# A change to a kernel

A Trainium2 kernel in raw Bass. Each change is traced through the code before it is run; then its result is given, and at the end why.

## The inputs

From the reference program:

~~~python
D_MODEL = 1024
BATCH = 1
SEQ = 512
DEPTH = 2
HEAD_DIM = 64
ROPE_THETA = 10000.0
RMS_EPS = 1e-6
Q_BLOCK = 128
NEG_INF = -1e30
FORCE = 1e30
POOL_WINDOWS = (2, 4, 8, 16)
POOL_GROUPS = len(POOL_WINDOWS)
POOL_GROUP_DIM = D_MODEL // 16
POOL_DIM = POOL_GROUPS * POOL_GROUP_DIM
POOL_MAXW = max(POOL_WINDOWS)
NSA_HEADS = D_MODEL // 128
NSA_KV_GROUPS = 2
NSA_HPG = NSA_HEADS // NSA_KV_GROUPS
NSA_DIM = NSA_HEADS * HEAD_DIM
NSA_KV_DIM = NSA_KV_GROUPS * HEAD_DIM
CMP_BLOCK = 32
CMP_STRIDE = 16
CMP_HIDDEN = 256
SEL_BLOCK = 64
SEL_COUNT = 16
WINDOW = 512
MOBA_HEADS = 4
MOBA_DIM = MOBA_HEADS * HEAD_DIM
MOBA_BLOCK = 256
MOBA_TOPK = 3
D_FF = ((8 * D_MODEL + 3 * 256 - 1) // (3 * 256)) * 256
IN_SIZES = (POOL_DIM, NSA_DIM, 6 * NSA_KV_DIM, 3 * NSA_HEADS, 3 * MOBA_DIM, 3 * D_MODEL)
IN_COLS = sum(IN_SIZES)
kernel_name = "hybrid_pool_nsa_moba_block"
_drawn_inputs = setup_inputs
def setup_inputs(seed: int = 0) -> dict:
    key = jax.random.key(seed)
    ks = jax.random.split(key, 20)
    f32 = jnp.float32
    def nrm(k, shape, s):
        return jax.random.normal(k, shape, f32) * s
    return {
        "x": nrm(ks[0], (BATCH, SEQ, D_MODEL), 1.0),
        "attn_norm": 1.0 + nrm(ks[1], (DEPTH, D_MODEL), 0.05),
        "w_in": nrm(ks[2], (DEPTH, D_MODEL, IN_COLS), D_MODEL ** -0.5),
        "b_in": nrm(ks[3], (DEPTH, IN_COLS), 0.02),
        "pool_w": nrm(ks[4], (DEPTH, POOL_GROUPS, POOL_GROUP_DIM, POOL_GROUP_DIM), POOL_GROUP_DIM ** -0.5),
        "pool_scale": 1.0 + nrm(ks[5], (DEPTH, POOL_DIM), 0.05),
        "cmp_pos": nrm(ks[6], (DEPTH, 2, CMP_BLOCK, HEAD_DIM), 0.1),
        "cmp_w1": nrm(ks[7], (DEPTH, 2, CMP_BLOCK * HEAD_DIM, CMP_HIDDEN), (CMP_BLOCK * HEAD_DIM) ** -0.5),
        "cmp_b1": nrm(ks[8], (DEPTH, 2, CMP_HIDDEN), 0.02),
        "cmp_w2": nrm(ks[9], (DEPTH, 2, CMP_HIDDEN, HEAD_DIM), CMP_HIDDEN ** -0.5),
        "cmp_b2": nrm(ks[10], (DEPTH, 2, HEAD_DIM), 0.02),
        "w_br_pool": nrm(ks[11], (DEPTH, POOL_DIM, D_MODEL), POOL_DIM ** -0.5),
        "w_br_nsa": nrm(ks[12], (DEPTH, NSA_DIM, D_MODEL), NSA_DIM ** -0.5),
        "w_br_moba": nrm(ks[13], (DEPTH, MOBA_DIM, D_MODEL), MOBA_DIM ** -0.5),
        "w_out": nrm(ks[14], (DEPTH, D_MODEL, D_MODEL), D_MODEL ** -0.5),
        "ffn_norm": 1.0 + nrm(ks[15], (DEPTH, D_MODEL), 0.05),
        "w_gate": nrm(ks[16], (DEPTH, D_MODEL, D_FF), D_MODEL ** -0.5),
        "w_up": nrm(ks[17], (DEPTH, D_MODEL, D_FF), D_MODEL ** -0.5),
        "w_down": nrm(ks[18], (DEPTH, D_FF, D_MODEL), D_FF ** -0.5),
        "final_norm": 1.0 + nrm(ks[19], (D_MODEL,), 0.05),
    }
def setup_inputs(seed=0):
    import zlib
    import numpy as np
    out = dict(_drawn_inputs(seed))
    spreads = {}
    factors = {'cmp_pos': 2.688, 'cmp_b1': 8.0, 'cmp_b2': 7.329}
    for name, (base, spread) in spreads.items():
        noise = np.random.default_rng([zlib.crc32(name.encode()), seed]).standard_normal(out[name].shape)
        drawn = base * np.exp(spread * noise) if base else spread * noise
        out[name] = __import__('jax').numpy.asarray(drawn.astype(out[name].dtype))
    for name, factor in factors.items():
        out[name] = (out[name] * factor).astype(out[name].dtype)
    return out
~~~

## The kernel

This version passes the check below. Parts that the changes do not touch are left out, as marked.

~~~python
from contextlib import ExitStack
import concourse.bass as bass
from concourse import mybir
ALU = mybir.AluOpType
ACT = mybir.ActivationFunctionType
AX = mybir.AxisListType
F32 = mybir.dt.float32
F32R = mybir.dt.float32r
BF16 = mybir.dt.bfloat16
ds = bass.ds
P = 128
D = 1024
S = 512
LAYERS = 2
DK = D // P
QT = S // P
HD = 64
# ... lines 18 to 23 left out
NCMP = (S - 32) // CMP_STRIDE + 1
# ... lines 25 to 28 left out
RING = 4
C_F1, C_MIX, C_AT, C_BR, C_OUT, C_GU, C_DN, NCH = 0, 18, 30, 50, 58, 66, 110, 132
# ... lines 31 to 44 left out
K_ID, K_ONE, K_COS, K_SIN, K_CM0, K_CM1, K_INV, K_INVW, NK = 0, 128, 256, 768, 1280, 1408, 1536, 1568, 1570
POOL_SQ = 6
DVE_LINKS, POOL_LINKS = 58, 30
def trunk(nc, xT, weights, vectors, small, hidden_bias, consts, causal, final_norm, out):
    KB = 1024
    base = 16640
    at = {}
    def place(name, shape, dt, offset):
        at[name] = offset
        return nc.alloc_sbuf_tensor_at(name, shape, dt, offset=base + offset)
# ... lines 55 to 74 left out
    qs = place("qs", [P, 6, S], F32, 128 * KB)
    ks = place("ks", [P, 4, S], F32, 140 * KB)
    vs = place("vs", [P, QT, 4, P], F32, 148 * KB)
    o_all = qs
    pcT = place("pcT", [P, 2, S], F32, 112 * KB)
# ... lines 80 to 86 stand in the diff
    cmp_s = place("cmp_s", [P, QT, 8, NC_PAD], F32, 156 * KB)
    cmp_p = place("cmp_p", [P, QT, 8, NC_PAD], F32, 160 * KB)
# ... lines 89 to 93 left out
    vt = place("vt", [P, 2, S], F32, 180 * KB)
    hid = place("hid", [P, 3, 256], F32, 96 * KB)
# ... lines 96 to 104 stand in the diff
    f_s = place("f_s", [P, 2, S], F32, 172 * KB)
    f_u = place("f_u", [P, 2, S], F32, 176 * KB)
    f_a = place("f_a", [P, 2, S], F32, 180 * KB)
    rstd = place("rstd", [P, S], F32, 184 * KB)
# ... lines 109 to 114 stand in the diff
    ng_hi = place("ng_hi", [P, DK * NG], F32R, o); o += 4 * 192
    ng_lo = place("ng_lo", [P, DK * NG], F32R, o); o += 4 * 192
    k16 = place("k16", [P, 2, P], BF16, o); o += 512
    gt = place("gt", [P, QT, GT_W], F32, o); o += 4 * QT * GT_W
# ... lines 119 to 122 left out
    row_sum = place("row_sum", [P, 4, 3, QT], F32, o); o += 192
# ... lines 124 to 128 left out
    ident = kon[:, K_ID:K_ID + P]
    ones = kon[:, K_ONE:K_ONE + P]
    cos = kon[:, K_COS:K_COS + S]
    sin = kon[:, K_SIN:K_SIN + S]
    cm_neg = kon[:, K_CM0:K_CM0 + QT * NC_PAD].rearrange("p (q n) -> p q n", q=QT)
    cm_one = kon[:, K_CM1:K_CM1 + QT * NC_PAD].rearrange("p (q n) -> p q n", q=QT)
    assert o_end <= nc.sbuf_usable_end, o_end - nc.sbuf_usable_end
    with ExitStack() as ctx:
        def sem(name):
            return ctx.enter_context(nc.semaphore(name))
        bank = [ctx.enter_context(nc.psum_tensor(f"bank{b}", [P, S], F32)) for b in range(8)]
        const_in = sem("const_in")
# ... lines 141 to 195 left out
        cpt_done = sem("cpt_done")
# ... lines 197 to 203 stand in the diff
        at_scale = sem("at_scale")
# ... lines 205 to 207 left out
        at_pv = sem("at_pv")
# ... lines 209 to 233 left out
        class Chain:
# ... lines 235 to 244 left out
            def leave(self):
                base, k, n, step, first = self.outer
                assert self.k - k == step - first * step, (self.s, self.k - k)
# ... lines 248 to 250 left out
        def flat_rows(dram, i):
            return dram[ds(i, 1)].rearrange("a p n -> p (a n)")
        def settle(eng):
            eng.sem_inc(passed, 1)
        def flat(ap):
            return ap.rearrange("p a s -> p (a s)")
        block = ctx.enter_context(nc.Block())
        @block.sync
        def _(sp):
            sp.dma_start(x[:, 0:2, :], xT[:, 0:2, :]).then_inc(x_first, 16)
            with sp.Fori(0, LAYERS) as l:
                sp.wait_ge(h_ready, 16 * l + 1)
                sp.dma_start(vec[:], flat_rows(vectors, l)).then_inc(small_in, 16)
                def loads(first, n):
                    with sp.Fori(0, n // RING) as i:
                        for j in range(RING):
                            slot = (first + j) % RING
                            sp.wait_ge(w_used, NCH * l + RING * i + (first + j + 1))
                            sp.dma_start(w_raw[:, slot, :], flat_rows(weights, NCH * l + RING * i + (first + j))
                                         ).then_inc(raw_in[slot], 16)
                def stack_tokens(kv):
                    if kv == 0:
                        sp.wait_ge(roped, 11 * l + 1)
                    else:
                        sp.wait_ge(y_done, NLIN * l + 2)
                        sp.wait_ge(cb_ready, 2 * l + 1)
                    for g in range(2):
                        src = cmp_src[HD * g:HD * g + HD, kv, :]
                        sp.dma_start(cmp_x[0:HD, g, :], src).then_inc(cx_in, 16)
                        sp.dma_start(cmp_x[HD:P, g, 0:S - 1], src[:, 1:S]).then_inc(cx_in, 16)
                def load_one(c, i=None):
# ... lines 282 to 303 stand in the diff
                loads(16, 4)
                stack_tokens(1)
                loads(20, 4)
                loads(24, 8)
# ... lines 308 to 322 stand in the diff
                sp.wait_ge(fin_done, n + 1)
                sp.dma_start(out[:, n, :], x[:, n, :]).then_inc(stored, 16)
            sp.wait_ge(stored, 16 * DK)
        @block.tensor
        def _(pe):
            pe.sem_inc(w_used, RING)
            pe.sem_inc(ms_done, 1)
# ... lines 330 to 336 stand in the diff
                return nc.tensor.matmul(dst, top, lo, start=False, stop=last, skip_group_check=skip)
            def column_tile(slot, dst, hi, lo, k0=0, k1=DK, each=None):
                for k in range(k0, k1):
                    if each is not None:
                        each(k)
                    mm = split_product(dst, w_top[:, slot, k * P:k * P + P], w_rem[:, slot, k * P:k * P + P],
# ... lines 343 to 349 left out
            with pe.Fori(0, LAYERS) as l:
                def turn_v(n):
# ... lines 352 to 354 left out
                    for t in range(QT):
# ... lines 356 to 374 left out
                def hidden_chunk(c, kv, q):
                    pe.wait_ge(w_ready, NCH * l + c + 1)
                    for jj in range(4):
                        top, rem = (w[:, c % RING, jj * 256:jj * 256 + 256] for w in (w_top, w_rem))
                        hi, lo = (b[:, kv, 4 * q + jj, :] for b in (cmp_bhi, cmp_blo))
                        dst = bank[7 - kv][0:2 * NCMP, 0:256]
# ... lines 381 to 392 left out
                for m, kind in enumerate(MIX):
# ... lines 394 to 427 left out
                    if m == K_END + 2:
                        pe.wait_ge(kc_ready, l + 1)
                        pe.wait_ge(roped, 11 * l + 11)
                        for qt in range(QT):
                            for h in range(8):
                                half = HD * (h % 2)
# ... lines 434 to 438 left out
                def gate_steps(i, t):
                    j, k0 = t // 4, 2 * (t % 4)
                    c = C_AT + j
# ... lines 442 to 454 left out
                for g in range(2):
                    for a in range(4):
                        for m in range(2):
                            mm = nc.tensor.matmul(bank[6][32 * a:32 * a + NCMP, g * HD:g * HD + HD],
                                                  hidT[:, 1, (m * 2 + g) * NCMP:(m * 2 + g + 1) * NCMP],
                                                  sw[:, W_2V + m * HD:W_2V + m * HD + HD], start=m == 0, stop=m == 1)
                mm.then_inc(vc_done, 1)
                pe.wait_ge(cp_ready, l + 1)
                for quad in range(2):
                    for qt in range(QT):
                        mm = nc.tensor.transpose(
                            bank[5 - quad][:, qt * P:qt * P + P],
                            cmp_p[:, qt, 4 * quad:4 * quad + 4, :].rearrange("p h n -> p (h n)"), ident)
# ... lines 468 to 471 left out
                for pair in range(4):
                    half = HD * (pair % 2)
# ... lines 474 to 487 stand in the diff
                    pe.wait_ge(at_exp, 80 * l + 16 * i + (t + 1 + 2))
# ... lines 489 to 492 left out
                    mm.then_inc(at_t, 1)
# ... lines 494 to 499 stand in the diff
                            pe.wait_ge(at_o, 6 * l + i + 1)
                        if h == 3 and last:
                            pe.wait_ge(at_o, 6 * l + 6)
                    for kt in range(qt + 1):
                        mm = nc.tensor.matmul(bank[4 + h % 2][:, qt * HD:qt * HD + HD], pT[:, t % 2, kt, :],
                                              st_v[:, h // 2, kt, HD * (h % 2):HD * (h % 2) + HD],
                                              start=kt == 0, stop=kt == qt)
                    mm.then_inc(at_pv, 1)
                def pair_out(i, dst, branches):
                    pe.wait_ge(at_scale, 20 * l + 4 * i + (2 * branches[-1] + 2 + 2))
                    pe.wait_ge(at_o, 6 * l + i + 1)
                    for qt in range(QT):
                        for s in branches:
                            mm = nc.tensor.matmul(dst[:, qt * P:qt * P + P], o_row[:, s, qt, :], ident,
                                                  start=s == branches[0], stop=s == branches[-1])
                    mm.then_inc(ot_done, 1)
# ... lines 516 to 522 stand in the diff
                            pe.wait_ge(co_ready, l + 1)
                        turn_probs(i, t)
                        if t >= 1:
                            tile_out(i, t - 1, first, last)
                        elif not first:
                            tile_out(i - 1, 15)
                        if t == 2 and not first:
                            pair_out(i - 1, bank[5], (0, 1))
                        if t == 10 and last:
                            pair_out(i, bank[5], (0,))
                        if t >= GATE_AHEAD or not first:
                            gate_steps(i, t)
                scores(0, 0)
# ... lines 536 to 541 left out
                for n in range(DK):
# ... lines 543 to 546 left out
                    slot, b = (C_BR + n) % RING, 3 * (n % 2)
                    column_tile(slot, bank[b][:], abc_hi, abc_lo, 0, 2, each)
                    column_tile(slot, bank[b + 1][:], abc_hi, abc_lo, 2, 6, each)
                    column_tile(slot, bank[b + 2][:], abc_hi, abc_lo, 6, 8, each).then_inc(w_used, 1)
                def out_products(n, k0, k1):
                    slot = (C_OUT + n) % RING
                    for k in range(k0, k1):
                        if n == 0:
                            pe.wait_ge(m_ready, 8 * l + k + 1)
                        mm = split_product(bank[6 + n % 2][:], w_top[:, slot, k * P:k * P + P],
                                           w_rem[:, slot, k * P:k * P + P], mg_hi[:, k, :], mg_lo[:, k, :],
# ... lines 558 to 581 left out
                def down(slot, hi, lo, first, last):
                    for n in range(DK):
                        mm = split_product(bank[n][:], w_top[:, slot, n * P:n * P + P],
                                           w_rem[:, slot, n * P:n * P + P], hi, lo, first, last)
                        if last and n < DK - 1:
# ... lines 587 to 594 left out
                with pe.Fori(0, 4) as i:
                    for j in range(4):
                        pe.wait_ge(w_ready, NCH * l + 4 * i + (C_DN + 2 + j + 1))
                        pe.wait_ge(f_ready, FT * l + 4 * i + (2 + j + 1))
                        down((C_DN + 2 + j) % RING, flat(act_hi[:, ds(4 * i + (2 + j), 1), :]),
                             flat(act_lo[:, ds(4 * i + (2 + j), 1), :]), False, False)
# ... lines 601 to 607 left out
        def _(act):
# ... lines 609 to 615 stand in the diff
            act.wait_ge(x_first, 16)
            def root(count, b=7):
                act.wait_ge(ms_done, count)
                nc.scalar.activation(rstd[:], bank[b][:], ACT.Sqrt, bias=epsb[:, 0:1], scale=1.0 / D
                                     ).then_inc(std_done, 1)
            with act.Fori(0, LAYERS) as l:
                act_order = Chain(act, act_chain, l, 16)
                act.wait_ge(small_in, 16 * l + 16)
                def prep(c, i=None):
                    slot = c % RING
                    if i is None:
                        act.wait_ge(raw_in[slot], 16 * (NCH // RING) * l + 16 * (c // RING + 1))
                    else:
                        act.wait_ge(raw_in[slot], 16 * (NCH // RING) * l + 16 * i + 16 * (c // RING + 1))
                    nc.scalar.copy(w_top[:, slot, :], w_raw[:, slot, :]).then_inc(w_split_hi, 1)
                def norm_tile(k, norm):
# ... lines 632 to 636 left out
                    nc.scalar.copy(h_hi[:, k, :], tmp[:, k % 2, :]).then_inc(xg_done, 1)
# ... lines 638 to 642 left out
                prep(0)
                for k in range(DK):
                    if k == 2:
                        act.wait_ge(x_rest, 16)
# ... lines 647 to 654 stand in the diff
                def blocks_hi(kv):
                    act.wait_ge(cb_ready, 2 * l + kv + 1)
# ... lines 657 to 663 stand in the diff
                    act.wait_ge(lin_evac, NLIN * l + c + 1)
# ... lines 665 to 693 left out
                act.wait_ge(lin_evac, NLIN * l + 19)
# ... lines 695 to 700 stand in the diff
                    if m in (K_END + 1, V_END + 1):
# ... lines 702 to 715 left out
                                                 scale=vec[:, V_PS + t:V_PS + t + 1]).then_inc(a_ready, 1)
# ... lines 717 to 722 stand in the diff
                act.wait_ge(co_done, l + 1)
                for pair in range(4):
                    ins = nc.scalar.copy(o_cmp[:, pair, :], bank[2 + pair][:])
# ... lines 726 to 733 left out
                def turn(i, last):
                    for t in range(16):
                        if t % 2:
                            qt = t % 4
                            act.wait_ge(at_t, 80 * l + 16 * i + (t + 1 + 2))
                            act.wait_ge(at_pv, 80 * l + 16 * i + (t + 1))
                            nc.scalar.copy(pT[:, 1, 0:qt + 1, :],
                                           bank[3][:, 0:(qt + 1) * P].rearrange("p (a b) -> p a b", b=P)
                                           ).then_inc(at_ca, 1)
                        if t + 1 < 16:
                            exp_tile(i, t + 1)
# ... lines 745 to 750 stand in the diff
                            act.wait_ge(lin_evac, NLIN * l + RING * i + (19 + MIX_G + j + 1))
                            nc.scalar.activation(flat(gates[:, ds(RING * i + (MIX_G + j), 1), :]),
                                                 tmp[:, (19 + MIX_G + j) % 2, :], ACT.Tanh,
                                                 bias=gb[:, ds(RING * i + (MIX_G + j + 1), 1)], scale=0.5
                                                 ).then_inc(y_done, 1)
                exp_tile(0, 0)
                with act.Fori(0, 4) as i:
                    turn(i, False)
                turn(4, True)
                act.wait_ge(at_o, 6 * l + 7)
                for k in range(DK):
                    src = a_out[:, k, :] if k < 2 else o_all[:, k - 2, :]
                    nc.scalar.copy(abc_hi[:, k, :], src).then_inc(abc_h, 1)
# ... lines 764 to 766 left out
                for n in range(DK):
                    prep(C_BR + n + 2)
# ... lines 769 to 771 left out
                for n in range(DK):
                    prep(C_OUT + n + 2)
# ... lines 774 to 776 left out
                prep(C_GU + 2)
                root(2 * l + 3)
                def ffn_hi(i, s):
                    act.wait_ge(fa_ready, FT * l + 2 * i + (s + 1))
                    nc.scalar.copy(flat(act_hi[:, ds(2 * i + s, 1), :]), f_a[:, s, :]).then_inc(fa_hi, 1)
                with act.Fori(0, FT // 2) as i:
                    for j in range(4):
                        prep(C_GU + j + 3, i)
# ... lines 785 to 790 left out
                with act.Fori(0, 4) as i:
                    for j in range(4):
                        prep(C_DN + 3 + j, i)
                for f in range(19, FT):
                    prep(C_DN + f)
# ... lines 796 to 804 left out
        def _(dve):
# ... lines 806 to 811 left out
            nc.vector.memset(epsb[:], EPS).then_inc(eps_set, 1)
# ... lines 813 to 819 stand in the diff
            def reciprocal_root(count):
                dve.wait_ge(std_done, count)
                nc.vector.reciprocal(rstd[:], rstd[:]).then_inc(rstd_done, 1)
                dve.wait_ge(rstd_done, count)
                settle(dve)
            with dve.Fori(0, LAYERS) as l:
                order = Chain(dve, dve_chain, l, DVE_LINKS)
                dve.wait_ge(small_in, 16 * l + 16)
                def prep(c, i=None):
                    slot = c % RING
                    dve.wait_ge(w_split_hi, NCH * l + (c + 1) if i is None else NCH * l + 4 * i + (c + 1))
                    nc.vector.tensor_tensor(w_rem[:, slot, :], w_raw[:, slot, :], w_top[:, slot, :], ALU.subtract
                                            ).then_inc(w_ready, 1)
                def norm_tile(k, norm):
                    dve.wait_ge(xg_done, 16 * l + 8 * norm + k + 1)
                    nc.vector.tensor_tensor(h_lo[:, k, :], tmp[:, k % 2, :], h_hi[:, k, :], ALU.subtract
# ... lines 836 to 839 left out
                prep(0)
                for k in range(DK):
# ... lines 842 to 849 stand in the diff
                                        ).then_inc(gb_done, 1)
                dve.wait_ge(ng_w, l + 1)
                nc.vector.tensor_tensor(ng_lo[:], sw[:, W_NG:W_NG + DK * NG], ng_hi[:], ALU.subtract
                                        ).then_inc(ng_split, 1)
                reciprocal_root(2 * l + 1)
                def blocks_rest(kv):
                    dve.wait_ge(cb_hi, 2 * l + kv + 1)
                    nc.vector.tensor_tensor(cmp_blo[:, kv], cmp_b[:, kv], cmp_bhi[:, kv], ALU.subtract
                                            ).then_inc(cb_lo, 1)
                def store_v(n):
                    dve.wait_ge(vt_done, 4 * l + n + 1)
                    nc.vector.tensor_copy(vs[:, :, n, :], bank[4 + n % 2][:].rearrange("p (t f) -> p t f", t=QT)
                                          ).then_inc(v_ready, 1)
                def pool_difference(t):
                    dve.wait_ge(pool_sum, 2 * l + t + 1)
                    for half, total in ((0, pool_b), (1, pool_c)):
                        r = slice(HD * half, HD * half + HD)
                        order.link(nc.vector.tensor_tensor(
                            pool_d[r, t, 0:16], total[r, 16:32], kon[r, K_INV + 16 * t:K_INV + 16 * t + 16], ALU.mult))
                        nc.vector.tensor_tensor(pool_d[r, t, 0:16], pool_d[r, t, 0:16], pool_u[r, 16:32],
                                                ALU.subtract)
                        ins = nc.vector.scalar_tensor_tensor(
                            out=pool_d[r, t, 16:S], in0=total[r, 32:16 + S], scalar=kon[r, K_INVW + t:K_INVW + t + 1],
                            in1=pool_u[r, 32:16 + S], op0=ALU.mult, op1=ALU.subtract)
                    ins.then_inc(d_ready, 1)
                for c in range(18):
                    dve.wait_ge(w_used, NCH * l + c + 1 + RING)
# ... lines 877 to 883 stand in the diff
                    if c == 17:
# ... lines 885 to 891 left out
                def gate_tile(n, i=None):
# ... lines 893 to 896 left out
                    else:
                        j = n - MIX_G
                        b = 7 - j % 2
                        dve.wait_ge(w_used, NCH * l + RING * i + (C_AT + j + 1 + RING))
# ... lines 901 to 906 stand in the diff
                    dve.wait_ge(bias_in, 16 * l + 16)
# ... lines 908 to 924 left out
                for m, kind in enumerate(MIX):
                    prep(C_MIX + m + 2)
                    if m == 4:
                        blocks_rest(1)
                    if m == 3:
                        dve.wait_ge(ngt_done, l + 1)
                        nc.vector.tensor_scalar(gt[:, :, 0:NG],
                                                bank[6][:, 0:QT * NG].rearrange("p (q g) -> p q g", q=QT), 0.5, 0.5,
# ... lines 933 to 944 left out
                    if m == K_END + 3:
                        dve.wait_ge(cs_done, l + 1)
                        for odd in range(2):
                            order.link(nc.vector.tensor_tensor(
                                cmp_s[:, :, odd:8:2, :],
                                bank[5 - odd][:].rearrange("p (q h n) -> p q h n", q=QT, h=4),
                                cm_neg.unsqueeze(2).to_broadcast([P, QT, 4, NC_PAD]), ALU.add))
                        order.link(nc.vector.tensor_reduce(st_c[:, 0, :], s3, AX.X, ALU.max))
                        nc.vector.tensor_tensor(s3, s3, st_c[:, 0, :].unsqueeze(2).to_broadcast([P, 32, NC_PAD]),
                                                ALU.subtract).then_inc(cs_arg, 1)
                    if m == V_END:
                        dve.wait_ge(cs_exp, l + 1)
                        for qt in range(QT):
                            mask = cm_one[:, qt:qt + 1, :].to_broadcast([P, 8, NC_PAD])
                            ins = nc.vector.tensor_tensor(cmp_p[:, qt], cmp_p[:, qt], mask, ALU.mult)
# ... lines 960 to 963 left out
                        order.link(nc.vector.tensor_tensor(
                            st_c[:, 3, :].rearrange("p (q h) -> p q h", q=QT),
                            st_c[:, 2, :].rearrange("p (q h) -> p q h", q=QT),
                            gt[:, :, 0:NG].rearrange("p q (h b) -> p q h b", b=3)[:, :, :, 0], ALU.mult))
# ... lines 968 to 973 stand in the diff
                    for a in range(4):
                        r = slice(32 * a, 32 * a + NCMP)
                        ins = nc.vector.tensor_tensor(vcmp[r, g, HD * (a % 2):HD * (a % 2) + HD],
                                                      bank[6][r, g * HD:g * HD + HD], vec[r, V_CB2V:V_CB2V + HD],
                                                      ALU.add)
                ins.then_inc(vc_ready, 1)
                def max_tile(i, t):
                    n = (t % 4 + 1) * P
                    dve.wait_ge(at_s, 80 * l + 16 * i + (t + 1))
                    nc.vector.tensor_reduce(row_max[:, t % 2:t % 2 + 1], bank[t % 2][:, 0:n], AX.X, ALU.max, negate=True
                                            ).then_inc(at_max, 1)
                def scale_head(i, h):
                    dve.wait_ge(at_pv, 80 * l + 16 * i + (4 * h + 4 + 2))
                    total, inverse, scale = (row_sum[:, h, k, :] for k in range(3))
                    order.link(nc.vector.reciprocal(inverse, total))
                    col = 24 if isinstance(i, int) and i == 4 else 6 * i + (3 * (h % 2) + 1 + h // 2)
                    gate = gt[:, :, col:col + 1] if isinstance(col, int) else gt[:, :, ds(col, 1)]
                    order.link(nc.vector.tensor_tensor(scale.unsqueeze(2), inverse.unsqueeze(2), gate, ALU.mult))
                    half = HD * (h % 2)
                    nc.vector.tensor_tensor(
                        o_row[:, h // 2, :, half:half + HD],
                        bank[4 + h % 2][:, 0:QT * HD].rearrange("p (q f) -> p q f", q=QT),
                        scale.unsqueeze(2).to_broadcast([P, QT, HD]), ALU.mult).then_inc(at_scale, 1)
                def turn(i, first, last):
                    for t in range(16):
                        if t + 1 < 16:
                            max_tile(i, t + 1)
                        elif not last:
                            max_tile(i + 1, 0)
                        if t % 2 == 0:
                            qt = t % 4
                            dve.wait_ge(at_t, 80 * l + 16 * i + (t + 1 + 2))
                            dve.wait_ge(at_pv, 80 * l + 16 * i + (t + 1))
                            nc.vector.tensor_copy(pT[:, 0, 0:qt + 1, :],
                                                  bank[2][:, 0:(qt + 1) * P].rearrange("p (a b) -> p a b", b=P)
                                                  ).then_inc(at_cd, 1)
                        if t % 4 == 0:
                            if t > 0:
                                scale_head(i, t // 4 - 1)
                            elif not first:
                                scale_head(i - 1, 3)
                        if t == 3 and not first:
                            dve.wait_ge(ot_done, 6 * l + i)
                            if isinstance(i, int):
                                o, o_c = o_all[:, 3, :], o_cmp[:, 3, :]
                            else:
                                o, o_c = flat(o_all[:, ds(i - 1, 1), :]), flat(o_cmp[:, ds(i - 1, 1), :])
                            nc.vector.tensor_tensor(o, bank[5][:], o_c, ALU.add).then_inc(at_o, 1)
# ... lines 1022 to 1027 stand in the diff
                            gate_tile(MIX_G + t // 4, i)
                max_tile(0, 0)
                turn(0, True, False)
                with dve.Fori(1, 4) as i:
                    order.enter(i, 3, 8, first=1)
                    turn(i, False, False)
                    order.leave()
                turn(4, False, True)
# ... lines 1036 to 1038 left out
                for k in range(DK):
                    src = a_out[:, k, :] if k < 2 else o_all[:, k - 2, :]
                    dve.wait_ge(abc_h, 8 * l + k + 1)
                    nc.vector.tensor_tensor(abc_lo[:, k, :], src, abc_hi[:, k, :], ALU.subtract
                                            ).then_inc(abc_ready, 1)
                def merged_rest(n):
                    dve.wait_ge(br_hi, 8 * l + n + 1)
                    nc.vector.scalar_tensor_tensor(out=mg_lo[:, n, :], in0=br_m[:, n % 2, :], scalar=0.5,
                                                   in1=mg_hi[:, n, :], op0=ALU.mult, op1=ALU.subtract
                                                   ).then_inc(m_ready, 1)
                for n in range(DK):
                    prep(C_BR + n + 2)
# ... lines 1051 to 1061 left out
                for n in range(DK):
                    prep(C_OUT + n + 2)
# ... lines 1064 to 1069 left out
                prep(C_GU + 2)
                reciprocal_root(2 * l + 2)
                def ffn_rest(i, s):
                    dve.wait_ge(fa_hi, FT * l + 2 * i + (s + 1))
                    nc.vector.tensor_tensor(flat(act_lo[:, ds(2 * i + s, 1), :]), f_a[:, s, :],
                                            flat(act_hi[:, ds(2 * i + s, 1), :]), ALU.subtract).then_inc(f_ready, 1)
                with dve.Fori(0, FT // 2) as i:
                    for j in range(4):
# ... lines 1078 to 1080 left out
                        prep(C_GU + j + 3, i)
# ... lines 1082 to 1084 left out
                with dve.Fori(0, 4) as i:
                    for j in range(4):
                        prep(C_DN + 3 + j, i)
                for f in range(19, FT):
                    prep(C_DN + f)
# ... lines 1090 to 1097 left out
            for n in range(DK):
                nc.vector.scalar_tensor_tensor(out=x[:, n, :], in0=x[:, n, :], scalar=fn[:, n:n + 1], in1=rstd[:],
# ... lines 1100 to 1106 stand in the diff
                pool.wait_ge(ms_done, norm + 1)
                settle(pool)
                order.link(nc.gpsimd.memset(ssq[:], 0.0))
                for k in range(POOL_SQ):
# ... lines 1111 to 1114 left out
                    settle(pool)
            with pool.Fori(0, LAYERS) as l:
# ... lines 1117 to 1119 left out
                def blocks(kv):
                    pool.wait_ge(cx_in, 128 * l + 64 * kv + 64)
                    for b in range(2):
                        src = cmp_x[:, :, 16 * b:16 * b + 16 * NCMP].rearrange("p g (n r) -> p r g n", r=16)[:, 0:16:2]
                        pos = vec[:, V_POS + 16 * kv + 8 * b:V_POS + 16 * kv + 8 * b + 8]
                        ins = nc.gpsimd.tensor_tensor(
# ... lines 1126 to 1131 stand in the diff
                    if kind in ("kc", "k", "q"):
                        s = rope_n % 2
                        dst = {"kc": cmp_src, "k": ks, "q": qs}[kind][:, idx, :]
# ... lines 1135 to 1139 left out
                        nc.gpsimd.tensor_tensor(dst, r_m[:, 0, :], r_m[:, 1, :], ALU.add).then_inc(roped, 1)
# ... lines 1141 to 1143 left out
                    elif kind == "u":
# ... lines 1145 to 1149 left out
                        def window(dst, src, shift):
                            return nc.gpsimd.tensor_tensor(dst[:, 16:16 + S], src[:, 16:16 + S],
                                                           src[:, 16 - shift:16 + S - shift], ALU.add)
# ... lines 1153 to 1248 left out
def kernel(**inputs):
# ... lines 1250 to 1254 left out
    consts, causal = constants(np)
# ... lines 1256 to 1268 left out
~~~

## The check

Each version is built for the chip and then run in the instruction-level simulator with its race detector on. The run must end, and the outputs must be finite and agree with the reference within bounds. A version can fail by a data race, a semaphore race, a deadlock, NaN or inf, wrong values, a read of memory that it has not written, or a refusal by the build. The simulator fills memory that was never written with NaN and refuses most reads of bytes that still belong to an earlier tile. The race detector takes semaphore waits and drains, with what follows from them, as order. Queue order serves between TensorE's matmuls and transposes, except in the row-tile case below; on another engine it does not order a compute instruction's write after an earlier compute instruction's read, whatever the distance. It also counts as data races, when nothing orders them, two engines on one PSUM bank and 32-partition quadrant, reads included; two matmuls from different row tiles of one tiling mode into one bank and quadrant; and two Pool instructions in which different Q7 cores both read or both write the same 16 partitions, the cores being counted from each operand's start partition. A wait on an engine's compute instruction covers its earlier compute instructions. Most reads of SBUF or PSUM bytes last written under another tensor's name are refused, padding included.

## Change 1, to the kernel above

~~~diff
--- before.py
+++ after.py
@@ -80,7 +80,6 @@
     o_cmp = place("o_cmp", [P, 4, S], F32, 120 * KB)
     probs = place("probs", [P, 2, S], F32, 156 * KB)
     pT = place("pT", [P, 2, QT, P], F32, 160 * KB)
-    o_row = place("o_row", [P, 2, QT, P], F32, 180 * KB)
     pool_u = place("pool_u", [P, 16 + S], F32, 156 * KB)
     pool_b = place("pool_b", [P, 16 + S], F32, 156 * KB + 2112)
     pool_c = place("pool_c", [P, 16 + S], F32, 156 * KB + 4224)
@@ -96,9 +95,15 @@
     hidT = place("hidT", [P, 2, 2 * 2 * NCMP], F32, 99 * KB)
     cb1 = place("cb1", [P, 2, 256], F32, 102 * KB)
     ng_sig = place("ng_sig", [P, S], F32, 100 * KB)
-    st_q = place("st_q", [P, 2, S], F32, 168 * KB)
-    st_k = place("st_k", [P, 2, S], F32, 172 * KB)
-    st_v = place("st_v", [P, 2, QT, P], F32, 176 * KB)
+    st_q = place("st_q", [P, 2, S], F32R, 168 * KB)
+    st_kh = place("st_kh", [P, 2, S], F32R, 172 * KB)
+    st_k = place("st_k", [P, 2, S], F32, 176 * KB)
+    st_kl = place("st_kl", [P, 2, S], F32R, 176 * KB)
+    st_v = place("st_v", [P, 2, QT, P], F32, 180 * KB)
+    q_hi = place("q_hi", [P, S], F32R, 186 * KB)
+    st_q_bytes = place("st_q_bytes", [P, 2, S], F32, 168 * KB)
+    q_hi_bytes = place("q_hi_bytes", [P, S], F32, 186 * KB)
+    q_lo = place("q_lo", [P, 6, S], F32R, 128 * KB)
     br_t = place("br_t", [P, 6, S], F32, 168 * KB)
     br_m = place("br_m", [P, 2, S], F32, 180 * KB)
     f_g = place("f_g", [P, 2, S], F32, 168 * KB)
@@ -109,6 +114,7 @@
     ssq = place("ssq", [P, S], F32, 186 * KB)
     tmp = place("tmp", [P, 2, S], F32, 188 * KB)
     kon = place("kon", [P, NK], F32, 192 * KB)
+    o_row = place("o_row", [P, 2, QT, P], F32, 192 * KB + 4 * K_COS)
     o = 192 * KB + 4 * 1576
     vec = place("vec", [P, NV], F32, o); o += 4 * 168
     sw = place("sw", [P, NSW], F32, o); o += 4 * NSW
@@ -197,7 +203,14 @@
         cpt_ready = sem("cpt_ready")
         co_done = sem("co_done")
         co_ready = sem("co_ready")
-        staged = [sem(f"staged{s}") for s in range(2)]
+        trig_in = sem("trig_in")
+        q_rounded = sem("q_rounded")
+        q_split = sem("q_split")
+        k_rounded = sem("k_rounded")
+        k_ready = sem("k_ready")
+        staged_q = [sem(f"staged_q{s}") for s in range(2)]
+        staged_k = [sem(f"staged_k{s}") for s in range(2)]
+        staged_v = [sem(f"staged_v{s}") for s in range(2)]
         at_s = sem("at_s")
         at_max = sem("at_max")
         at_exp = sem("at_exp")
@@ -282,22 +295,40 @@
                     at_c = NCH * l + c if i is None else NCH * l + RING * i + c
                     sp.wait_ge(w_used, at_c + 1)
                     sp.dma_start(w_raw[:, c % RING, :], flat_rows(weights, at_c)).then_inc(raw_in[c % RING], 16)
-                def stage(s, q_src, kv_tile, heads):
-                    sp.dma_start(st_q[:, s, :], q_src).then_inc(staged[s], 16)
+                def stage_q(head):
+                    r = slice(HD * head, HD * head + HD)
+                    sp.dma_start(st_q_bytes[0:HD, head, :], q_hi_bytes[r, :]).then_inc(staged_q[head], 16)
+                    return r
+                def stage_q_lo(r, head, q_src):
+                    sp.dma_start(st_q_bytes[HD:P, head, :], q_src[r, :]).then_inc(staged_q[head], 16)
+                def stage_k(s, kv_tile, g):
+                    for half in range(2):
+                        sp.dma_start(st_k[HD * half:HD * half + HD, s, :], ks[HD * g:HD * g + HD, kv_tile, :]
+                                     ).then_inc(staged_k[s], 16)
+                def stage_v(s, kv_tile, heads):
                     for half, g in enumerate(heads):
-                        sp.dma_start(st_k[HD * half:HD * half + HD, s, :],
-                                     ks[HD * g:HD * g + HD, kv_tile, :]).then_inc(staged[s], 16)
                         sp.dma_start(st_v[:, s, :, HD * half:HD * half + HD],
-                                     vs[:, :, kv_tile, HD * g:HD * g + HD]).then_inc(staged[s], 16)
-                def turn(i, q_srcs, kv_tiles, heads):
-                    for j in range(RING):
-                        load_one(C_AT + RING + j, i)
-                        if j % 2:
-                            s = j // 2
-                            sp.wait_ge(at_pv, 80 * l + 16 * i + (8 * s + 8 + 2))
-                            stage(s, q_srcs[s], kv_tiles[s], heads)
+                                     vs[:, :, kv_tile, HD * g:HD * g + HD]).then_inc(staged_v[s], 16)
+                def turn(i, q_src, k_srcs, v_tiles, heads):
+                    load_one(C_AT + RING, i)
+                    sp.wait_ge(at_s, 80 * l + 16 * i + 8)
+                    stage_k(0, *k_srcs[0])
+                    load_one(C_AT + RING + 1, i)
+                    sp.wait_ge(at_pv, 80 * l + 16 * i + (8 + 2))
+                    stage_v(0, v_tiles[0], heads)
+                    sp.wait_ge(at_s, 80 * l + 16 * i + 12)
+                    sp.wait_ge(q_split, 6 * l + i + 2)
+                    stage_q_lo(stage_q(0), 0, q_src)
+                    load_one(C_AT + RING + 2, i)
+                    sp.wait_ge(at_s, 80 * l + 16 * i + 16)
+                    stage_q_lo(stage_q(1), 1, q_src)
+                    stage_k(1, *k_srcs[1])
+                    load_one(C_AT + RING + 3, i)
+                    sp.wait_ge(at_pv, 80 * l + 16 * i + (16 + 2))
+                    stage_v(1, v_tiles[1], heads)
                 loads(0, 4)
                 sp.dma_start(sw[:], flat_rows(small, l)).then_inc(sw_in, 16)
+                sp.dma_start(kon[:, K_COS:K_CM0], consts[:, K_COS:K_CM0]).then_inc(trig_in, 16)
                 loads(4, 12)
                 sp.dma_start(flat(cb1[:]), flat_rows(hidden_bias, l)).then_inc(bias_in, 16)
                 stack_tokens(0)
@@ -308,15 +339,25 @@
                 sp.wait_ge(roped, 11 * l + 11)
                 sp.wait_ge(v_ready, 4 * l + 4)
                 for s in range(2):
-                    stage(s, qs[:, 0, :], s, (0, 0))
+                    stage_k(s, s, 0)
+                    stage_v(s, s, (0, 0))
                 load_one(32)
+                sp.wait_ge(q_split, 6 * l + 1)
+                for head in range(2):
+                    stage_q_lo(stage_q(head), head, qs[:, 0, :])
                 load_one(33)
                 for g, turns in ((0, (0, 1)), (1, (1, 3))):
                     with sp.Fori(*turns) as i:
-                        q_src = flat(qs[:, ds(i + 1, 1), :])
-                        turn(i, (q_src, q_src), (0, 1), (g, g))
-                turn(3, (qs[:, 4, :], qs[:, 5, :]), (2, 3), (0, 1))
-                for c in range(50, 56):
+                        turn(i, flat(qs[:, ds(i + 1, 1), :]), ((0, g), (1, g)), (0, 1), (g, g))
+                turn(3, qs[:, 4, :], ((2, 0), (2, 1)), (2, 3), (0, 1))
+                for head in range(2):
+                    sp.wait_ge(at_s, 80 * l + 64 + 4 * head + 4)
+                    if head == 0:
+                        sp.wait_ge(q_split, 6 * l + 6)
+                    stage_q_lo(stage_q(head), head, qs[:, 5, :])
+                    stage_k(head, 3, head)
+                    load_one(C_AT + 5 * RING + head)
+                for c in range(C_AT + 5 * RING + 2, 56):
                     load_one(c)
                 loads(56, 76)
             for n in range(DK):
@@ -330,7 +371,7 @@
             pe.sem_inc(at_pv, 2)
             pe.sem_inc(at_t, 2)
             pe.wait_ge(eps_set, 6)
-            pe.wait_ge(const_in, 48)
+            pe.wait_ge(const_in, 64)
             def split_product(dst, top, rem, hi, lo, first, last, skip=False):
                 nc.tensor.matmul(dst, top, hi, start=first, stop=False, skip_group_check=skip)
                 nc.tensor.matmul(dst, rem, hi, start=False, stop=False, skip_group_check=skip)
@@ -474,14 +515,20 @@
                     mm = nc.tensor.matmul(bank[2 + pair][:], vcmp[half:half + HD, pair // 2, :],
                                           pcT[half:half + HD, pair // 2, :], start=True, stop=True)
                 mm.then_inc(co_done, 1)
-                def scores(i, t):
-                    s, half, qt = t // 8, HD * (t // 4 % 2), t % 4
-                    if t % 8 == 0:
-                        pe.wait_ge(staged[s], 400 * l + 80 * i + 80)
+                def scores(i, t, moba=False):
+                    h, qt = t // 4, t % 4
+                    head, slot = h % 2, h % 2 if moba else h // 2
+                    if qt == 0 and (h < 2 or moba):
+                        pe.wait_ge(staged_q[head], 192 * l + (32 * i + 32 if h < 2 else 192))
+                    if qt == 0 and (h % 2 == 0 or moba):
+                        pe.wait_ge(k_ready, 12 * l + (8 + h + 1 if moba else 2 * i + (h // 2 + 1)))
                     pe.wait_ge(at_exp, 80 * l + 16 * i + (t + 1))
                     n = (qt + 1) * P
-                    nc.tensor.matmul(bank[t % 2][:, 0:n], st_q[half:half + HD, s, qt * P:qt * P + P],
-                                     st_k[half:half + HD, s, 0:n], start=True, stop=False)
+                    cols = slice(qt * P, qt * P + P)
+                    nc.tensor.matmul(bank[t % 2][:, 0:n], st_q[:, head, cols], st_kh[:, slot, 0:n],
+                                     start=True, stop=False)
+                    nc.tensor.matmul(bank[t % 2][:, 0:n], st_q[0:HD, head, cols], st_kl[0:HD, slot, 0:n],
+                                     start=False, stop=False)
                     nc.tensor.matmul(bank[t % 2][:, qt * P:n], k16[:, 0, :], k16[:, 1, :],
                                      start=False, stop=True).then_inc(at_s, 1)
                 def turn_probs(i, t):
@@ -494,6 +541,8 @@
                 def tile_out(i, t, first=False, last=False):
                     h, qt = t // 4, t % 4
                     pe.wait_ge(at_ca if t % 2 else at_cd, 40 * l + 8 * i + (t // 2 + 2))
+                    if t % 8 == 0:
+                        pe.wait_ge(staged_v[t // 8], 160 * l + 32 * i + 32)
                     if qt == 0:
                         pe.wait_ge(at_scale, 20 * l + 4 * i + (h + 1))
                         if h == 1 and not first:
@@ -516,7 +565,7 @@
                 def attention_turn(i, first, last):
                     for t in range(16):
                         if t + 1 < 16:
-                            scores(i, t + 1)
+                            scores(i, t + 1, last)
                         elif not last:
                             scores(i + 1, 0)
                         if t == 0 and first:
@@ -609,7 +658,8 @@
             act.sem_inc(at_exp, 2)
             act.sem_inc(at_ca, 1)
             act.dma_start(probs[:, 0, 0:P], causal).then_inc(const_in, 16)
-            act.dma_start(kon[:], consts).then_inc(const_in, 16)
+            for cols in (slice(0, K_COS), slice(K_CM0, NK)):
+                act.dma_start(kon[:, cols], consts[:, cols]).then_inc(const_in, 16)
             act.dma_start(fn[:], final_norm).then_inc(const_in, 16)
             act.dma_start(x[:, 2:DK, :], xT[:, 2:DK, :]).then_inc(x_rest, 16)
             act.wait_ge(eps_set, 6)
@@ -647,8 +697,8 @@
                     norm_tile(k, 0)
                 prep(1)
                 squares(2 * l)
-                prep(2)
-                prep(3)
+                for c in (2, 3, 4):
+                    prep(c)
                 act.wait_ge(sw_in, 16 * l + 16)
                 nc.scalar.copy(ng_hi[:], sw[:, W_NG:W_NG + DK * NG]).then_inc(ng_w, 1)
                 root(2 * l + 2)
@@ -657,7 +707,7 @@
                     nc.scalar.copy(cmp_bhi[:, kv], cmp_b[:, kv]).then_inc(cb_hi, 1)
                 roped_n = 0
                 for c in range(18):
-                    if 1 <= c < 17:
+                    if 2 <= c < 17:
                         prep(c + 3)
                     kind, idx = F1[c][1], F1[c][2]
                     t_in, bias = tmp[:, c % 2, :], vec[:, V_B1N + c:V_B1N + c + 1]
@@ -695,6 +745,15 @@
                 act.wait_ge(gb_done, l + 1)
                 nc.scalar.activation(ng_sig[0:NG, :], tmp[0:NG, 0, :], ACT.Tanh, bias=gb[0:NG, 0:1], scale=0.5
                                      ).then_inc(y_done, 1)
+                def split_q_hi(pair, first=False):
+                    if not first:
+                        for head in range(2):
+                            act.wait_ge(staged_q[head], 192 * l + 32 * pair)
+                    src = qs[:, pair, :] if isinstance(pair, int) else flat(qs[:, ds(pair, 1), :])
+                    nc.scalar.copy(q_hi[:], src).then_inc(q_rounded, 1)
+                def split_k_hi(s, count):
+                    act.wait_ge(staged_k[s], 192 * l + count)
+                    nc.scalar.copy(st_kh[:, s, :], st_k[:, s, :]).then_inc(k_rounded, 1)
                 gate_n = 0
                 for m, kind in enumerate(MIX):
                     prep(C_MIX + m + 2)
@@ -717,6 +776,8 @@
                     if m == K_END + 4:
                         act.wait_ge(cs_arg, l + 1)
                         nc.scalar.activation(cmp_p[:], cmp_s[:], ACT.Exp).then_inc(cs_exp, 1)
+                        split_q_hi(0, first=True)
+                        split_k_hi(0, 32)
                 for quad in range(2):
                     act.wait_ge(cpt_done, 2 * l + quad + 1)
                     nc.scalar.copy(pcT[:, quad, :], bank[5 - quad][:]).then_inc(cpt_ready, 1)
@@ -745,6 +806,16 @@
                         elif not last:
                             exp_tile(i + 1, 0)
                         j = t // 4
+                        if t == 1:
+                            split_k_hi(1, 32 * i + 32)
+                        if t == 5 and not last:
+                            split_q_hi(i + 1)
+                        if t == 11 and not last:
+                            split_k_hi(0, 32 * i + 64)
+                        if t == 1 and last:
+                            split_q_hi(5)
+                        if t in (5, 9) and last:
+                            split_k_hi(t // 9, 192)
                         if t % 4 == 1:
                             prep(C_AT + j + 2, i)
                         if t % 4 == 3:
@@ -813,7 +884,7 @@
             nc.vector.memset(kcmp[:], 0.0).then_inc(eps_set, 1)
             nc.vector.memset(vcmp[:], 0.0).then_inc(eps_set, 1)
             nc.vector.memset(gt[:], 1.0).then_inc(eps_set, 1)
-            dve.wait_ge(const_in, 48)
+            dve.wait_ge(const_in, 64)
             nc.vector.tensor_copy(k16[:, 0, :], ident).then_inc(eps_set, 1)
             nc.vector.tensor_copy(k16[:, 1, :], probs[:, 0, 0:P]).then_inc(eps_set, 1)
             dve.wait_ge(eps_set, 6)
@@ -842,8 +913,8 @@
                     norm_tile(k, 0)
                 prep(1)
                 squares(2 * l)
-                prep(2)
-                prep(3)
+                for c in (2, 3, 4):
+                    prep(c)
                 nc.vector.tensor_scalar(qb[:, 0:6], vec[:, V_B1N + 6:V_B1N + 12], QSCALE, None, ALU.mult
                                         ).then_inc(qb_done, 1)
                 nc.vector.tensor_scalar(gb[:, 0:25], vec[:, V_BNG:V_BNG + 25], 0.5, None, ALU.mult
@@ -877,7 +948,7 @@
                     if c >= 2:
                         dve.wait_ge(y_done, NLIN * l + c - 1)
                     nc.vector.tensor_tensor(tmp[:, c % 2, :], bank[c % 4][:], rstd[:], ALU.mult).then_inc(lin_evac, 1)
-                    if 1 <= c < 17:
+                    if 2 <= c < 17:
                         prep(c + 3)
                     if c >= 15:
                         store_v(c - 15)
@@ -901,6 +972,17 @@
                         dve.wait_ge(y_done, NLIN * l + RING * i + (19 + n - 1))
                     nc.vector.tensor_tensor(tmp[:, (19 + n) % 2, :], bank[b][:], rstd[:], ALU.mult
                                             ).then_inc(lin_evac, 1)
+                def split_q_lo(pair):
+                    dve.wait_ge(q_rounded, 6 * l + pair + 1)
+                    at_pair = pair if isinstance(pair, int) else ds(pair, 1)
+                    src, dst = qs[:, at_pair, :], q_lo[:, at_pair, :]
+                    if not isinstance(pair, int):
+                        src, dst = flat(src), flat(dst)
+                    nc.vector.tensor_tensor(dst, src, q_hi[:], ALU.subtract).then_inc(q_split, 1)
+                def split_k_lo(s, count):
+                    dve.wait_ge(k_rounded, 12 * l + count)
+                    nc.vector.tensor_tensor(st_kl[0:HD, s, :], st_k[0:HD, s, :], st_kh[0:HD, s, :], ALU.subtract
+                                            ).then_inc(k_ready, 1)
                 def gelu(kv):
                     c = C_MIX + (V_END if kv else K_END)
                     dve.wait_ge(w_used, NCH * l + c + 1 + RING)
@@ -968,6 +1050,8 @@
                         nc.vector.tensor_tensor(p3, p3, st_c[:, 3, :].unsqueeze(2).to_broadcast([P, 32, NC_PAD]),
                                                 ALU.mult).then_inc(cp_ready, 1)
                         gelu(1)
+                        split_q_lo(0)
+                        split_k_lo(0, 1)
                 store_hidden(1)
                 dve.wait_ge(vc_done, l + 1)
                 for g in range(2):
@@ -1022,6 +1106,16 @@
                         if t == 11 and last:
                             dve.wait_ge(ot_done, 6 * l + 5)
                             nc.vector.tensor_copy(o_all[:, 4, :], bank[5][:]).then_inc(at_o, 1)
+                        if t == 1:
+                            split_k_lo(1, 2 * i + 2)
+                        if t == 5 and not last:
+                            split_q_lo(i + 1)
+                        if t == 11 and not last:
+                            split_k_lo(0, 2 * i + 3)
+                        if t == 1 and last:
+                            split_q_lo(5)
+                        if t in (5, 9) and last:
+                            split_k_lo(t // 9, 11 + t // 9)
                         if t % 4 == 2:
                             prep(C_AT + t // 4 + 2, i)
                         if t % 4 == 3:
@@ -1100,7 +1194,7 @@
                                                op0=ALU.mult, op1=ALU.mult).then_inc(fin_done, 1)
         @block.gpsimd
         def _(pool):
-            pool.wait_ge(const_in, 48)
+            pool.wait_ge(const_in, 64)
             pool.wait_ge(x_first, 16)
             pool.wait_ge(x_rest, 16)
             def squares(order, norm):
@@ -1126,6 +1220,7 @@
                             cmp_b[:, kv, 8 * b:8 * b + 8, :].rearrange("p j (g n) -> p j g n", g=2), src,
                             pos.unsqueeze(2).unsqueeze(3).to_broadcast([P, 8, 2, NCMP]), ALU.add)
                     ins.then_inc(cb_ready, 1)
+                pool.wait_ge(trig_in, 16 * l + 16)
                 rope_n = 0
                 for c in range(18):
                     kind, idx = F1[c][1], F1[c][2]
~~~

### Trace

1. Hunks in order.
- a. `o_row` leaves 180 KB.
- b. New places: `st_q` F32R 168 KB, `st_kh` F32R 172 KB, `st_k` F32 and `st_kl` F32R both 176 KB, `st_v` 180 KB, `q_hi` F32R 186 KB. Aliases: `st_q_bytes` 168 KB, `q_hi_bytes` 186 KB, `q_lo` F32R 128 KB (over `qs`).
- c. `o_row` now lies over the cos/sin columns of `kon`.
- d. New semaphores `trig_in`, `q_rounded`, `q_split`, `k_rounded`, `k_ready`, `staged_q/k/v`.
- e. SP: `stage` splits into `stage_q`, `stage_q_lo`, `stage_k`, `stage_v`; cos/sin are reloaded per layer.
- f. SP: first staging, turns, the extra MoBA staging.
- g. PE: `const_in` 64.
- h. PE `scores`: two F32R matmuls and the mask into `bank[t % 2]`.
- i. PE `tile_out` waits on `staged_v`.
- j. `scores` gets `last` as `moba`.
- k. ACT loads `kon` in two parts.
- l, m. ACT runs `prep(4)` earlier.
- n, o, p. ACT `split_q_hi`, `split_k_hi` and their calls.
- q, r, s. DVE `const_in` 64, `prep(4)` earlier.
- t, u, v. DVE `split_q_lo`, `split_k_lo` and their calls.
- w, x. Pool `const_in` 64 and the `trig_in` wait.

2. `const_in`: causal, two `kon` parts and `fn` give 4 × 16 = 64, matching all three waits. Columns 256..1279 arrive only through `trig_in`, and Pool waits for `16 * l + 16` before its rope loop. `o_row` is 2·4·128·4 = 4096 bytes, exactly 1024 columns. The layer-1 reload follows `sp.wait_ge(h_ready, 16 * l + 1)` and `loads(0, 4)`, whose `w_used` waits are met by PE work late in layer 0, after every `pair_out` read of `o_row`. After the reload the bytes carry the name `kon` again, and Pool reads them as `kon`.

3. Counts per layer.
- `staged_q[h]`: 32 at the start, 4 turns × 32, 32 extra = 192. PE waits `32 * i + 32` up to 160 and then 192.
- `staged_k[s]`: 32 + 128 + 32 = 192.
- `staged_v[s]`: 32 + 128 = 160, and PE waits `32 * i + 32` up to 160 at i = 4.
- `q_rounded` and `q_split`: 1 + 4 + 1 = 6.
- `k_rounded` and `k_ready`: 1 at the start, 5 at t = 1, 4 at t = 11, 2 at t = 5 and 9 of the last turn = 12.
- DVE `split_k_lo` counts: 1; turn 0 gives 2, 3; turn 3 gives 8, 9; turn 4 gives 10, 11, 12.
- PE MoBA waits `8 + h + 1`: h = 1 wants 10, h = 2 wants 11, h = 3 wants 12. `scores(4, 0)` is called with `moba=False` and waits 2·4 + 1 = 9 on slot 0, the same slot as MoBA head 0.
Every total agrees with its per-layer constant.

4. Can `prep(4)` earlier stall? `prep(4)` waits on `raw_in[0]` at 32. SP's load of chunk 4 waits `w_used >= 5`, which is the initial 4 plus PE finishing chunk 0. On ACT, `prep(4)` now precedes `root(2 * l + 2)`; on DVE it precedes `reciprocal_root`. `rstd` enters only at the DVE evacuation `tensor_tensor(tmp, bank[c % 4], rstd)`, so chunk 0's product does not visibly need it. PE's waits for chunk 0 are left out. Chunks 0..4 are prepared up front and c = 2..16 gives 5..19, so none is lost.

5. Who writes the bytes at 186 KB, and under which name are they read?
- Writer on ACT: `nc.scalar.copy(q_hi[:], src).then_inc(q_rounded, 1)`, under the tensor `q_hi`.
- DVE reads them as `q_hi[:]` in `split_q_lo`, which matches.
- SP then waits `q_split >= 6 * l + 1` and issues `sp.dma_start(st_q_bytes[0:HD, head, :], q_hi_bytes[r, :])`.
- `q_hi_bytes` is a separate `place` at 186 KB, and no printed line ever writes it; it is new in this diff.
The timing is ordered through `q_rounded` and `q_split`. The name is not: the last write was under `q_hi` and the read is under `q_hi_bytes`. The check states that most reads of bytes last written under another tensor's name are refused. This occurs at l = 0, head 0, on every schedule.

6. The next DMA has the same shape of fault. `split_q_lo(0)` writes `q_lo[:, 0, :]` at 128 KB, and `stage_q_lo(..., qs[:, 0, :])` reads those bytes as `qs`. Further on, PE reads `st_q[:, head, cols]` where the DMAs wrote `st_q_bytes`. Three cross-name reads stand on the path to the first score matmul. The passing code's printed overlays (`probs`, `st_q`, `pT`) were each written under their own name before being read, and `o_all = qs` is one tensor, so none of them is a precedent for this.

7. Is anything met earlier? ACT calls `split_q_hi(0, first=True)` at `m == K_END + 4`, after `act.wait_ge(cs_arg, l + 1)`.
- `cs_arg` follows `cs_done`, which follows PE's wait `roped >= 11 * l + 11` and its compressed-score matmuls. So `qs` is written, and PE's reads of it finish before DVE overwrites it as `q_lo`.
- `q_hi` overlays `ssq`. ACT has passed `root(2 * l + 2)`, which waits on `ms_done`; the `ssq` readers are left out.
- `split_k_hi(0, 32)` needs SP's first `stage_k`, which SP reaches after `loads(24, 8)`. Its last load, chunk 31, waits `w_used >= 32`, meaning chunks 0..27 (m up to 9) are used. Chunk 27 is prepared at m = 7. The value of `K_END` is left out, so whether ACT blocks before that `prep` cannot be settled. With `K_END + 4 >= 7` there is no cycle.
- `st_v` now overlays `vt` at 180 KB, and SP waits `v_ready >= 4 * l + 4` first, after the `vt_done` transposes.

8. In-place operations. `split_k_lo` reads `st_k` and writes `st_kl` on identical bytes, element for element, after ACT's read (`k_rounded`). PE reads `st_kl[0:HD]` under that name, and `st_kh` under its own. Restaging `st_k` slot 0 waits `at_s >= 16 * i + 8`, after scores t = 0..7. ACT's rewrite of `st_kh` waits on `staged_k`, which follows that wait.

9. Legality. The SP DMAs are F32 to F32, so none casts. The Trainium skill, "DMA: Bandwidth & Descriptors", states that a float32r destination always casts and casting is GpSimd-only, which the `_bytes` aliases avoid. The second score matmul uses 64 rows after a 128-row matmul in the same bank. These are different tiling modes, and the 64-row tile always starts at partition 0, so the row-tile rule does not fire. Whether the build objects to F32R operands filled through an F32 alias, the Trainium skill does not say.

10. Weighing. The counts close, and no race shows in the printed lines. A deadlock in step 7 or a build refusal in step 9 would depend on unseen lines. The read of `q_hi_bytes` after a write under `q_hi` is certain on every schedule, with the `qs` and `st_q` reads behind it. The forecast is a refused read of bytes belonging to another tensor's name at the first `stage_q` of layer 0.

Verdict before the run: it reads memory that it has not written, or goes out of bounds (chance of passing: 20 in 100).

### Result

The version read memory that it had not written, or went out of bounds.

~~~text
RuntimeError: Attempt to read data for sbuf tensor q_hi_bytes_97 (id: 54) accessed memory that's potentially conflicting with
  - q_hi_95 (line 54, 
~~~

## Why change 1 failed

Another version passed the same check. Against the failing version (the hunks that bear on the fault; 2 others are left out):

~~~diff
--- before.py
+++ after.py
@@ -101,9 +101,6 @@
     st_kl = place("st_kl", [P, 2, S], F32R, 176 * KB)
     st_v = place("st_v", [P, 2, QT, P], F32, 180 * KB)
     q_hi = place("q_hi", [P, S], F32R, 186 * KB)
-    st_q_bytes = place("st_q_bytes", [P, 2, S], F32, 168 * KB)
-    q_hi_bytes = place("q_hi_bytes", [P, S], F32, 186 * KB)
-    q_lo = place("q_lo", [P, 6, S], F32R, 128 * KB)
     br_t = place("br_t", [P, 6, S], F32, 168 * KB)
     br_m = place("br_m", [P, 2, S], F32, 180 * KB)
     f_g = place("f_g", [P, 2, S], F32, 168 * KB)
@@ -297,10 +294,10 @@
                     sp.dma_start(w_raw[:, c % RING, :], flat_rows(weights, at_c)).then_inc(raw_in[c % RING], 16)
                 def stage_q(head):
                     r = slice(HD * head, HD * head + HD)
-                    sp.dma_start(st_q_bytes[0:HD, head, :], q_hi_bytes[r, :]).then_inc(staged_q[head], 16)
+                    sp.dma_start(st_q[0:HD, head, :].bitcast(F32), q_hi[r, :].bitcast(F32)).then_inc(staged_q[head], 16)
                     return r
                 def stage_q_lo(r, head, q_src):
-                    sp.dma_start(st_q_bytes[HD:P, head, :], q_src[r, :]).then_inc(staged_q[head], 16)
+                    sp.dma_start(st_q[HD:P, head, :].bitcast(F32), q_src[r, :]).then_inc(staged_q[head], 16)
                 def stage_k(s, kv_tile, g):
                     for half in range(2):
                         sp.dma_start(st_k[HD * half:HD * half + HD, s, :], ks[HD * g:HD * g + HD, kv_tile, :]
@@ -974,11 +973,8 @@
                                             ).then_inc(lin_evac, 1)
                 def split_q_lo(pair):
                     dve.wait_ge(q_rounded, 6 * l + pair + 1)
-                    at_pair = pair if isinstance(pair, int) else ds(pair, 1)
-                    src, dst = qs[:, at_pair, :], q_lo[:, at_pair, :]
-                    if not isinstance(pair, int):
-                        src, dst = flat(src), flat(dst)
-                    nc.vector.tensor_tensor(dst, src, q_hi[:], ALU.subtract).then_inc(q_split, 1)
+                    q = qs[:, pair, :] if isinstance(pair, int) else flat(qs[:, ds(pair, 1), :])
+                    nc.vector.tensor_tensor(q.bitcast(F32R), q, q_hi[:], ALU.subtract).then_inc(q_split, 1)
                 def split_k_lo(s, count):
                     dve.wait_ge(k_rounded, 12 * l + count)
                     nc.vector.tensor_tensor(st_kl[0:HD, s, :], st_k[0:HD, s, :], st_kh[0:HD, s, :], ALU.subtract
~~~

The message names the pair: a read of `q_hi_bytes` over bytes held by `q_hi`. Both are placed at `186 * KB`. ACT writes them with `nc.scalar.copy(q_hi[:], src).then_inc(q_rounded, 1)`. DVE waits on `q_rounded` and increments `q_split`. SP waits `q_split >= 6 * l + 1` and issues `sp.dma_start(st_q_bytes[0:HD, head, :], q_hi_bytes[r, :])` at l = 0, head 0. No printed line writes `q_hi_bytes`. The deciding rule is the check's own, as the message confirms for this DMA's read: most reads of bytes last written under another tensor's name are refused.

The repair deletes the three aliases and reads `q_hi[r, :].bitcast(F32)`, so writer and reader share one tensor and the DMA still does not cast. It also removes the other two cross-name reads the trace named: the DMAs write `st_q[...].bitcast(F32)`, and `split_q_lo` writes `q.bitcast(F32R)` under the name `qs`. Those two refusals were not run. The passing version has neither.

The addresses, the bytes and the `q_rounded`/`q_split` order of this read are unchanged in the printed hunks, so the repair fixes the naming and satisfies the check. For this read only the checker objects: the code orders the DMA after ACT's completed write, so a chip would read the intended bytes.

The trace in hindsight. Step 5 decided it, with the pair the message names and the right cause. The counts recount as given: 192, 192, 160, 6, 12 and 64. Step 6's two further reads were never reached, and the passing version removes both. Steps 4 and 7 rested on left-out lines: PE's chunk-0 waits, `K_END` and the `ssq` readers. SP in the failing run got past chunk 4's load, `loads(24, 8)` and the first `stage_k` before the refused read, so neither cycle arose in layer 0. The passing version ends, but two of its hunks are left out, so it is not shown to keep every wait. Step 9's build doubt is settled, since this version built and ran to the refused read.

To carry over. When a change adds a second `place` at the same offset only to see the bytes as another dtype (F32 over F32R for an SP DMA), check that each read uses the tensor name of the last write. A `bitcast` of the one tensor keeps the name; a new alias does not.
